# A change to a kernel

A Trainium2 kernel in raw Bass for eight cores. Each change is traced through the code before it is run; then its result is given, and at the end why.

## The reference

~~~python
import jax, jax.numpy as jnp
from jax import lax
import numpy as np
D_MODEL = 1024
BATCH = 8
SEQ = 4096
DEPTH = 1
HEAD_DIM = 128
HEADS_PER_GROUP = 4
DILATED_GROUPS = ((128, 1), (512, 4), (2048, 16))
N_GROUPS = 3
N_ATTN_HEADS = N_GROUPS * HEADS_PER_GROUP
ATTN_WIDTH = N_ATTN_HEADS * HEAD_DIM
ATTN_OUT_WIDTH = HEADS_PER_GROUP * HEAD_DIM
BLOCK = 128
CONV_WIDTH = D_MODEL
CONV_K = 3
D_FF = 4 * D_MODEL
N_MOD = 6
IN_COLS = 3 * ATTN_WIDTH + 3 * CONV_WIDTH + 2 * D_MODEL
EPS = 1e-6
NEG_INF = -1e30
kernel_name = "hybrid_dilated_attn_shortconv_gated_block"
def rmsnorm(x, g):
    xf = x.astype(jnp.float32)
    y = xf * lax.rsqrt(jnp.mean(xf * xf, axis=-1, keepdims=True) + EPS)
    return (y * g.astype(jnp.float32)).astype(x.dtype)
def alibi_slopes(n):
    return 2.0 ** (-8.0 * jnp.arange(1, n + 1, dtype=jnp.float32) / n)
def dilated_window_attention(q, k, v, window, dilation, slopes):
    B, S, H, E = q.shape
    n_win = window // dilation
    span = dilation * BLOCK
    s_pad = -(-S // span) * span
    L = s_pad // dilation
    nb = L // BLOCK
    def to_blocks(t):
        t = jnp.pad(t, ((0, 0), (0, s_pad - S), (0, 0), (0, 0)))
        t = t.reshape(B, L, dilation, H, E).transpose(0, 2, 1, 3, 4)
        return t.reshape(B, dilation, nb, BLOCK, H, E)
    def with_prev(t):
        prev = jnp.concatenate([jnp.zeros_like(t[:, :, :1]), t[:, :, :-1]], axis=2)
        return jnp.concatenate([prev, t], axis=3)
    qb = to_blocks(q)
    kw = with_prev(to_blocks(k))
    vw = with_prev(to_blocks(v))
    scores = jnp.einsum('brnqhe,brnkhe->brnhqk', qb, kw,
                        preferred_element_type=jnp.float32) * (E ** -0.5)
    qi = jnp.arange(BLOCK)[:, None]
    kj = jnp.arange(2 * BLOCK)[None, :]
    delta = BLOCK + qi - kj
    in_window = (delta >= 0) & (delta <= n_win)
    has_key = (jnp.arange(nb)[:, None, None] > 0) | (kj[None] >= BLOCK)
    mask = in_window[None] & has_key
    bias = -slopes[:, None, None] * (delta * dilation).astype(jnp.float32)
    scores = jnp.where(mask[:, None], scores + bias, NEG_INF)
    m = jnp.max(scores, axis=-1, keepdims=True)
    p = jnp.exp(scores - m)
    denom = jnp.sum(p, axis=-1, keepdims=True)
    o = jnp.einsum('brnhqk,brnkhe->brnqhe', p, vw.astype(jnp.float32))
    o = o / jnp.swapaxes(denom, 3, 4)
    lse = (m + jnp.log(denom))[..., 0]
    o = o.reshape(B, dilation, L, H, E).transpose(0, 2, 1, 3, 4).reshape(B, s_pad, H, E)[:, :S]
    lse = lse.transpose(0, 1, 2, 4, 3).reshape(B, dilation, L, H)
    lse = lse.transpose(0, 2, 1, 3).reshape(B, s_pad, H)[:, :S]
    return o, lse
def causal_short_conv(u, w):
    return lax.conv_general_dilated(
        u, w[:, None, :].astype(u.dtype), window_strides=(1,), padding=[(CONV_K - 1, 0)],
        dimension_numbers=('NWC', 'WIO', 'NWC'), feature_group_count=u.shape[-1])
def setup_inputs(seed: int = 0) -> dict:
    key = jax.random.key(seed)
    ks = jax.random.split(key, 16)
    f32 = jnp.float32
    nrm = lambda k, shape, s: jax.random.normal(k, shape, f32) * s
    return {
        "x": jax.random.normal(ks[0], (BATCH, SEQ, D_MODEL), f32),
        "c": jax.random.normal(ks[1], (BATCH, D_MODEL), f32),
        "w_ada": nrm(ks[2], (DEPTH, D_MODEL, N_MOD * D_MODEL), D_MODEL ** -0.5),
        "b_ada": nrm(ks[3], (DEPTH, N_MOD * D_MODEL), 0.01),
        "g_norm_mix": 1.0 + nrm(ks[4], (DEPTH, D_MODEL), 0.02),
        "w_in": nrm(ks[5], (DEPTH, D_MODEL, IN_COLS), D_MODEL ** -0.5),
        "b_gate": nrm(ks[6], (DEPTH, 2 * D_MODEL), 0.01),
        "conv_w": nrm(ks[7], (DEPTH, CONV_K, CONV_WIDTH), CONV_K ** -0.5),
        "w_branch_attn": nrm(ks[8], (DEPTH, ATTN_OUT_WIDTH, D_MODEL), ATTN_OUT_WIDTH ** -0.5),
        "w_branch_conv": nrm(ks[9], (DEPTH, CONV_WIDTH, D_MODEL), CONV_WIDTH ** -0.5),
        "w_out": nrm(ks[10], (DEPTH, D_MODEL, D_MODEL), D_MODEL ** -0.5),
        "g_norm_mlp": 1.0 + nrm(ks[11], (DEPTH, D_MODEL), 0.02),
        "w_mlp_in": nrm(ks[12], (DEPTH, D_MODEL, D_FF), D_MODEL ** -0.5),
        "w_mlp_out": nrm(ks[13], (DEPTH, D_FF, D_MODEL), D_FF ** -0.5),
        "g_norm_final": 1.0 + nrm(ks[14], (D_MODEL,), 0.02),
    }
def reference(x, c, w_ada, b_ada, g_norm_mix, w_in, b_gate, conv_w, w_branch_attn,
              w_branch_conv, w_out, g_norm_mlp, w_mlp_in, w_mlp_out, g_norm_final):
    B, S, D = x.shape
    slopes = alibi_slopes(N_ATTN_HEADS)
    widths = [ATTN_WIDTH] * 3 + [CONV_WIDTH] * 3 + [D_MODEL]
    split_pts = [int(s) for s in np.cumsum(widths)]
    c_act = jax.nn.silu(c)
    for l in range(DEPTH):
        mod = (c_act @ w_ada[l] + b_ada[l])[:, None, :]
        shift1, scale1, gate1, shift2, scale2, gate2 = jnp.split(mod, N_MOD, axis=-1)
        h = rmsnorm(x, g_norm_mix[l]) * (1.0 + scale1) + shift1
        proj = h @ w_in[l]
        q, k, v, cb, cc, cx, g_a, g_b = jnp.split(proj, split_pts, axis=-1)
        q = q.reshape(B, S, N_ATTN_HEADS, HEAD_DIM)
        k = k.reshape(B, S, N_ATTN_HEADS, HEAD_DIM)
        v = v.reshape(B, S, N_ATTN_HEADS, HEAD_DIM)
        outs, lses = [], []
        for gi, (window, dilation) in enumerate(DILATED_GROUPS):
            hs = slice(gi * HEADS_PER_GROUP, (gi + 1) * HEADS_PER_GROUP)
            o_g, lse_g = dilated_window_attention(q[:, :, hs], k[:, :, hs], v[:, :, hs],
                                                  window, dilation, slopes[hs])
            outs.append(o_g)
            lses.append(lse_g)
        w_grp = jax.nn.softmax(jnp.stack(lses), axis=0)
        o_attn = jnp.einsum('gbsh,gbshe->bshe', w_grp, jnp.stack(outs))
        y_attn = o_attn.reshape(B, S, ATTN_OUT_WIDTH).astype(x.dtype) @ w_branch_attn[l]
        u = causal_short_conv(cc * cx, conv_w[l])
        y_conv = (cb * u) @ w_branch_conv[l]
        ba, bb = jnp.split(b_gate[l], 2)
        merged = jax.nn.sigmoid(g_a + ba) * y_attn + jax.nn.sigmoid(g_b + bb) * y_conv
        x = x + gate1 * (merged @ w_out[l])
        h2 = rmsnorm(x, g_norm_mlp[l]) * (1.0 + scale2) + shift2
        x = x + gate2 * (jnp.square(jax.nn.relu(h2 @ w_mlp_in[l])) @ w_mlp_out[l])
    return rmsnorm(x, g_norm_final)
~~~

## The kernel

This version passes the check below. Parts that the changes do not touch are left out, as marked.

~~~python
import numpy as np
import concourse.bass as bass
import concourse.mybir as mybir
from concourse.alu_op_type import AluOpType as ALU
from concourse.bass_utils import run_bass_kernel_spmd
F32 = mybir.dt.float32
BF16 = mybir.dt.bfloat16
AF = mybir.ActivationFunctionType
D = 1024
S = 4096
NT = S // 128
KC = D // 128
DFF = 4096
IN_COLS = 9728
EPS = 1e-6
DIL = (1, 4, 16)
N_HEADS = 12
ENGS = ('pe', 'act', 'dve', 'pool', 'sp')
QSEMS = {'sp': 24, 'pool': 8, 'act': 8}
NEG = -30000.0
ROWB = 207 * 1024
CELL = 64
class Op:
    __slots__ = ('eng', 'fn', 'deps', 'is_dma', 'signal', 'rank', 'sem', 'cnt', 'prev', 'idx')
class Prog:
    def __init__(self):
        self.ops = {e: [] for e in ENGS}
        self.last = {}
        self.users = {}
        self.seen = {}
    def cells(self, a):
# ... lines 32 to 55 left out
        return got
    def add(self, eng, fn, reads=(), writes=(), rk=(), wk=(), is_dma=False, extra=()):
        op = Op()
        op.eng = eng
# ... lines 60 to 103 left out
    def emit(self, nc):
# ... lines 105 to 116 left out
        psem = {e: nc.alloc_semaphore('prog_' + e) for e in ('pe', 'act', 'dve', 'pool')}
        for q in ENGS:
# ... lines 119 to 121 left out
            sems = [nc.alloc_semaphore('dma_%s_%d' % (q, i)) for i in range(n_s)]
# ... lines 123 to 133 left out
        def emit_eng(e, E):
            known = {}
            def need(waits, d, pec):
# ... lines 137 to 143 left out
                k = id(key)
                if k not in waits or waits[k][1] < val:
                    waits[k] = (key, val)
            for op in prog.ops[e]:
# ... lines 148 to 151 left out
                if op.is_dma and op.prev is not None:
                    need(waits, op.prev, False)
                for k, (sem, val) in waits.items():
                    if known.get(k, 0) >= val:
# ... lines 156 to 167 left out
            def _(E):
                emit_eng('pe', E)
# ... lines 170 to 181 left out
class Builder:
    def __init__(self):
        nc = self.nc = bass.Bass('TRN2', target_bir_lowering=False)
        self.P = Prog()
        self.big = nc.alloc_sbuf_tensor('big', [128, ROWB // 4], F32)
        self.ps = [nc.alloc_psum_tensor('ps%d' % b, [128, 512], F32) for b in range(8)]
        self.stores = []
        self.bank = 0
    def din(self, name, shape, dt=F32):
        return self.nc.dram_tensor(name, list(shape), dt, kind='ExternalInput').ap()
    def dint(self, name, shape, dt):
        return self.nc.dram_tensor(name, list(shape), dt, kind='Internal').ap()
    def f32(self, kb, n, parts=128):
        o = int(kb * 1024)
        assert o % 64 == 0 and o + 4 * n <= ROWB, (kb, n)
        return self.big[0:parts, o // 4: o // 4 + n]
    def bf16(self, kb, n, parts=128):
        o = int(kb * 1024)
        assert o % 64 == 0 and o + 2 * n <= ROWB, (kb, n)
        return self.big[0:parts, o // 4: o // 4 + n // 2].bitcast(BF16)
    def psf(self, b):
        return self.ps[b][:, :]
    def psb(self, b):
        return self.ps[b][:, :].bitcast(BF16)
    def next_bank(self):
        b = self.bank % 8
        self.bank += 1
        return b
    def mm(self, out, lhsT, rhs, start, stop):
        return self.P.add('pe', lambda E: E.matmul(out, lhsT=lhsT, rhs=rhs, start=start, stop=stop),
                          reads=[lhsT, rhs], writes=[out])
    def tr(self, out, in_, identity):
        return self.P.add('pe', lambda E: E.transpose(out=out, in_=in_, identity=identity),
                          reads=[in_, identity], writes=[out])
    def act(self, out, in_, func, bias=None, scale=None, accum=None):
        kw = {}
        rd = [in_]
        wr = [out]
        if bias is not None:
            kw['bias'] = bias
            rd.append(bias)
        if scale is not None:
            kw['scale'] = scale
            if not isinstance(scale, float):
                rd.append(scale)
        if accum is not None:
            kw['accum_out'] = accum
            wr.append(accum)
        return self.P.add('act', lambda E: E.activation(out=out, in_=in_, func=func, **kw), reads=rd, writes=wr)
    def tt(self, eng, out, a, b, op):
        return self.P.add(eng, lambda E: E.tensor_tensor(out=out, in0=a, in1=b, op=op), reads=[a, b], writes=[out])
    def ts(self, eng, out, a, s1, s2, op0, op1=None):
        rd = [a] + [s for s in (s1, s2) if s is not None and not isinstance(s, float)]
        kw = {} if op1 is None else {'op1': op1}
        return self.P.add(eng, lambda E: E.tensor_scalar(out=out, in0=a, scalar1=s1, scalar2=s2, op0=op0, **kw),
                          reads=rd, writes=[out])
    def stt(self, eng, out, a, s, b, op0, op1):
        rd = [a, b] + ([] if isinstance(s, float) else [s])
        return self.P.add(eng, lambda E: E.scalar_tensor_tensor(out=out, in0=a, scalar=s, in1=b, op0=op0, op1=op1),
                          reads=rd, writes=[out])
    def cp(self, eng, out, a):
        return self.P.add(eng, lambda E: E.tensor_copy(out=out, in_=a), reads=[a], writes=[out])
    def memset(self, eng, out, v):
        return self.P.add(eng, lambda E: E.memset(out, v), writes=[out])
    def dma(self, q, out, in_, rk=(), wk=(), store=False, after=()):
        o = self.P.add(q, lambda E: E.dma_start(out=out, in_=in_), reads=[in_], writes=[out], rk=rk, wk=wk,
                       is_dma=True, extra=after)
        if store:
            self.stores.append(o)
        return o
    def load_cols(self, out, w, c0, n, after=()):
        return self.dma('pool', out, w[:, c0:c0 + n].rearrange('(k p) n -> p k n', p=128), after=after)
def front(B, io, C):
    P = B.P
    hT, idb, ones32, modc, onesc = C['hT'], C['idb'], C['ones32'], C['modc'], C['ones32'][:, 0:1]
    ring = [B.f32(68.5 + 8 * i, 2048) for i in range(3)]
    accm = B.f32(92.5, 2048)
    wv = [B.bf16(100.5 + 8 * i, 8 * 512).rearrange('p (k n) -> p k n', k=8) for i in range(3)]
    xt = [B.f32(k, D) for k in (124.5, 128.5, 140.5, 144.5, 156.5, 160.5)]
    xn = [B.bf16(172.5 + 2 * i, D) for i in range(4)]
    bb = B.f32(192.5, 512)
    junk = B.bf16(194.5, D)
    vst = [B.bf16(196.5 + i, 512) for i in range(6)]
    gst = B.f32(203.5, 512)
    id32 = B.f32(206, 128)
    n = {'x': 0, 'v': 0, 'st': 0, 'e': 0}
    def load_x(t):
        if t < 8:
            for i in range(4):
                r = t * 512 + i * 128
                B.dma('sp', xt[(t * 4 + i) % 6], io['x'][r:r + 128, :])
    B.dma('sp', C['c_sb'], io['ccol'])
    B.dma('sp', id32, io['ident'])
    load_x(0)
    def ada_load(p, k):
        B.dma('sp', ring[(p * 8 + k) % 3], io['w_ada'][k * 128:(k + 1) * 128, p * 2048:(p + 1) * 2048])
    def ada(p, k):
        w, c = ring[(p * 8 + k) % 3], C['cact'][:, k:k + 1]
        if k == 0:
            return B.ts('dve', accm, w, c, None, ALU.mult)
        return B.stt('dve', accm, w, c, accm, ALU.mult, ALU.add)
    for k in range(3):
        ada_load(0, k)
    B.dma('sp', C['bcol'], io['bcol'])
    B.dma('sp', C['gcol'], io['gcol'])
    B.dma('sp', C['bgate'], io['bgate'])
    B.dma('sp', C['convw'], io['convw'])
    B.cp('dve', idb, id32)
    B.memset('dve', C['onesb'], 1.0)
    B.memset('dve', ones32, 1.0)
    B.act(C['c_sig'], C['c_sb'], AF.Sigmoid)
    B.tt('dve', C['cact'], C['c_sb'], C['c_sig'], ALU.mult)
    def stats(t):
        st = C['stat'][t]
        tiles = [xt[(t * 4 + i) % 6] for i in range(4)]
        for i in range(4):
            B.act(junk, tiles[i], AF.Square, accum=st[:, i:i + 1])
        B.ts('dve', st[:, 0:4], st[:, 0:4], 1.0 / D, EPS, ALU.mult, ALU.add)
        B.act(st[:, 4:8], st[:, 0:4], AF.Sqrt)
        P.add('dve', lambda E: E.reciprocal(out=st[:, 8:12], in_=st[:, 4:8]), reads=[st[:, 4:8]],
              writes=[st[:, 8:12]])
        for i in range(4):
            B.ts('dve', xn[i], tiles[i], st[:, 8 + i:9 + i], None, ALU.mult)
    def flip(t, kp):
        b = B.next_bank()
        for kk in range(2):
            k = kp * 2 + kk
            for i in range(4):
                c0 = kk * 512 + i * 128
                B.tr(B.psb(b)[:, c0:c0 + 128], xn[i][:, k * 128:(k + 1) * 128], idb)
        if t == 0:
            B.act(hT[:, t, kp * 2:kp * 2 + 2, :], B.psb(b).rearrange('p (k t) -> p k t', k=2), AF.Copy)
            return
        for kk in range(2):
            k = kp * 2 + kk
            B.act(hT[:, t, k, :], B.psb(b)[:, kk * 512:(kk + 1) * 512], AF.Identity,
                  bias=modc[:, 8 + k:9 + k], scale=modc[:, k:k + 1])
    stats(0)
    for kp in range(4):
        flip(0, kp)
    for k in range(8):
        o = ada(0, k)
        if k + 3 < 8:
            ada_load(0, k + 3)
        if k == 1:
            B.load_cols(wv[0], io['w_in'], 3072, 512, after=[o])
        if k == 3:
            C['load_w'](0, after=[o])
    load_x(1)
    for p in (1, 2):
        B.load_cols(wv[p], io['w_in'], 3072 + p * 512, 512, after=[o])
    b = B.next_bank()
    pm = B.psf(b)
    for k in range(16):
        B.mm(pm[:, k:k + 1], accm[:, k * 128:(k + 1) * 128], onesc, True, True)
    B.tt('dve', modc[:, 8:16], pm[:, 0:8], C['bcol'][:, 0:8], ALU.add)
    B.tt('dve', modc[:, 0:8], pm[:, 8:16], C['bcol'][:, 8:16], ALU.add)
    B.stt('dve', modc[:, 0:8], modc[:, 0:8], 1.0, C['gcol'][:, 0:8], ALU.add, ALU.mult)
    for k in range(8):
        B.ts('dve', hT[:, 0, k, :], hT[:, 0, k, :], modc[:, k:k + 1], modc[:, 8 + k:9 + k], ALU.mult, ALU.add)
    def gate_rows(v, col0):
        for half in range(2):
            hs = slice(half * 512, (half + 1) * 512)
            b = B.next_bank()
            B.mm(B.psf(b), ones32, accm[:, col0 + half * 512:col0 + (half + 1) * 512], True, True)
            m0 = (2 if v == 0 else 5) * D + half * 512
            B.dma('sp', bb, io['b_ada'][0:1, m0:m0 + 512].partition_broadcast(128))
            B.tt('dve', gst, B.psf(b), bb, ALU.add)
            B.dma('sp', io['gbd'][v][:, hs], gst, wk=[('gbd', v, half)])
    def sums(col0):
        b = B.next_bank()
        for k in range(8):
            B.mm(B.psf(b)[:, k:k + 1], accm[:, col0 + k * 128:col0 + (k + 1) * 128], onesc, True, True)
        return B.psf(b)[:, 0:8]
    def end_pass(p):
        if p == 1:
            gate_rows(0, 0)
            B.tt('dve', modc[:, 24:32], sums(1024), C['bcol'][:, 24:32], ALU.add)
        else:
            B.tt('dve', modc[:, 16:24], sums(0), C['bcol'][:, 32:40], ALU.add)
            B.stt('dve', modc[:, 16:24], modc[:, 16:24], 1.0, C['gcol'][:, 8:16], ALU.add, ALU.mult)
            gate_rows(1, 1024)
    def value(t, g, i):
        b = B.next_bank()
        for k in range(8):
            B.mm(B.psf(b), hT[:, t, k, i * 128:(i + 1) * 128], wv[g][:, k, :], k == 0, k == 7)
        s = vst[n['v'] % 6]
        n['v'] += 1
        if n['v'] % 2:
            B.cp('dve', s, B.psf(b))
        else:
            B.act(s, B.psf(b), AF.Copy)
        r = t * 512 + i * 128
        B.dma('sp', io['vd'][g][r:r + 128, :], s, wk=[('vd', g, t, i)])
    late = [(p, k) for p in (1, 2) for k in range(8)]
    for p, k in late[:3]:
        ada_load(p, k)
    done = 0
    for t in range(8):
        groups = [(g, i) for g in range(3) for i in range(4)]
        for q, (g, i) in enumerate(groups):
            value(t, g, i)
            if q == 3 and t < 7:
                stats(t + 1)
                load_x(t + 2)
            if q == 4:
                C['load_v0'](t)
            if q in (5, 6) and t < 7:
                if done < 16 and not (t == 0 and q == 5):
                    p, k = late[done]
                    ada(p, k)
                    if done + 3 < 16:
                        ada_load(*late[done + 3])
                    done += 1
                    if k == 7:
                        end_pass(p)
            if q == 1 and 1 <= t and done < 16:
                p, k = late[done]
                ada(p, k)
                if done + 3 < 16:
                    ada_load(*late[done + 3])
                done += 1
                if k == 7:
                    end_pass(p)
            if q >= 8 and t < 7:
                flip(t + 1, q - 8)
        for u in C['qk'](0, t):
            u(B.next_bank)
        if t >= 2:
            B.dma('sp', io['hTd'][t], hT[:, t], wk=[('hTd', t)])
    assert done == 16, done
class Attention:
    def __init__(self, B, io, C):
        self.B, self.io, self.C = B, io, C
        self.acc = B.f32(100.5, 2 * S).rearrange('p (c t) -> p c t', c=2)
        self.q = [B.bf16(132.5, S), B.bf16(140.5, S)]
        self.k = [B.bf16(148.5, S), B.bf16(156.5, S)]
        self.v = [B.bf16(164.5 + 8 * i, S).rearrange('p (b e) -> p b e', b=32) for i in range(2)]
        self.w = [B.bf16(182.5 + 4 * i, 8 * 256).rearrange('p (k m n) -> p k m n', k=8, m=2) for i in range(2)]
        self.bias = [B.f32(190.5 + 2 * i, 512) for i in range(2)]
        self.sb = [B.f32(194.5 + 2 * i, 512) for i in range(3)]
        self.p = [B.bf16(200.5 + i, 512) for i in range(3)]
        self.heads = [(0, 0), (0, 2), (0, 1)] + [(j, g) for j in range(1, 4) for g in (2, 1, 0)]
        self.fill = 0
    def fill_bank(self):
        self.fill += 1
        return 5 + self.fill % 3
    def load_w(self, hi, after=()):
        j, g = self.heads[hi]
        for m in range(2):
            self.B.load_cols(self.w[hi % 2][:, :, m, :], self.io['w_in'], m * 1536 + (4 * g + j) * 128, 128, after)
    def load_bias(self, hi):
        j, g = self.heads[hi]
        self.B.dma('sp', self.bias[hi % 2], self.io['abias'][4 * g + j])
    def load_v0(self, t):
        src = self.io['vd'][0][t * 512:(t + 1) * 512, 0:128].rearrange('(n p) e -> p n e', p=128)
        self.B.dma('sp', self.v[0][:, 4 * t:4 * t + 4, :], src, rk=[('vd', 0, t, i) for i in range(4)])
    def load_v(self, hi):
        j, g = self.heads[hi]
        d = DIL[g]
        nb = 32 // d
        dst = self.v[hi % 2].rearrange('p (r n) e -> p r n e', r=d)
        src = self.io['vd'][g][:, j * 128:(j + 1) * 128].rearrange('(n p r) e -> p r n e', p=128, r=d)
        rk = [('vd', g, t, i) for t in range(8) for i in range(4)]
        if d == 4:
            for r in range(d):
                self.B.dma('sp', dst[:, r], src[:, r], rk=rk)
        else:
            for n in range(nb if d == 16 else 1):
                if d == 16:
                    self.B.dma('sp', dst[:, :, n, :], src[:, :, n, :], rk=rk)
                else:
                    self.B.dma('sp', dst[:, 0], src[:, 0], rk=rk)
    def qk(self, hi, t, kdve=False):
        B = self.B
        j, g = self.heads[hi]
        d = DIL[g]
        ws = hi % 2
        def unit(m):
            def u(bank):
                b = bank()
                for k in range(8):
                    B.mm(B.psf(b), self.w[ws][:, k, m, :], self.C['hT'][:, t, k, :], k == 0, k == 7)
                src = B.psf(b).rearrange('p (m r) -> p r m', r=d)
                dst = (self.q, self.k)[m][ws].rearrange('p (r l) -> p r l', r=d)
                dst = dst[:, :, t * (512 // d):(t + 1) * (512 // d)]
                if m == 0:
                    B.act(dst, src, AF.Copy, scale=float(128 ** -0.5))
                elif kdve:
                    B.cp('dve', dst, src)
                else:
                    B.act(dst, src, AF.Copy)
            return u
        return [unit(0), unit(1)]
# ... lines 476 to 479 left out
    def scores(self, hi, pm):
        B = self.B
        j, g = self.heads[hi]
        nb = 32 // DIL[g]
        ws = hi % 2
        qb = self.order(g)[pm]
# ... lines 486 to 489 left out
        if s0 == 0:
            B.mm(sc[:, 0:128], k(qb - 1), q(qb), True, True)
        B.mm(sc[:, 128:384], k(qb), q(qb, 2), True, True)
        B.mm(sc[:, 384:512], k(qb + 1), q(qb + 1), True, True)
        v = slice(s0 * 128, 512)
        B.tt('dve', self.sb[s][:, v], sc[:, v], self.bias[ws][:, v], ALU.add)
        B.act(self.p[s][:, v], self.sb[s][:, v], AF.Exp)
    def pv(self, hi, pm):
        B = self.B
        j, g = self.heads[hi]
        d = DIL[g]
        nb = 32 // d
        v = self.v[hi % 2]
        qb = self.order(g)[pm]
        s0 = 1 if qb % nb == 0 else 0
        gp = hi * 16 + pm
        pb = B.psf(3 + gp % 2)
        p = self.p[gp % 3]
        p4 = p.rearrange('p (b t q) -> p b t q', b=2, t=2)
        ones = self.C['onesb']
        B.mm(pb[:, 0:256], v[:, qb, :], p[:, 128:384], True, False)
        if s0 == 0:
            B.mm(pb[:, 0:128], v[:, qb - 1, :], p[:, 0:128], False, False)
        B.mm(pb[:, 128:256], v[:, qb + 1, :], p[:, 384:512], False, True)
        if s0 == 0:
            B.mm(pb[:, 256:512], ones, p4[:, :, 0, :], True, False)
            B.mm(pb[:, 256:512], ones, p4[:, :, 1, :], False, True)
        else:
            B.mm(pb[:, 256:512], ones, p4[:, :, 1, :], True, False)
            B.mm(pb[:, 384:512], ones, p[:, 256:384], False, True)
        r, m = divmod(qb, nb)
        st = r + d * 128 * m
        av = self.acc[:, :, st: st + 255 * d + 1: d]
        pvv = pb.rearrange('p (c t) -> p c t', c=2)
        if hi % 3 == 0:
            B.act(av, pvv, AF.Copy)
        else:
            B.tt('dve', av, pvv, av, ALU.add)
    def finalize(self, j, p0, p1):
        B = self.B
        for p in range(p0, p1):
            sl = slice(p * 512, (p + 1) * 512)
            den = self.acc[:, 1, sl]
            B.act(den, den, AF.Ln)
            B.act(den, den, AF.Exp, scale=-1.0)
            B.tt('dve', self.C['oT'][:, j, sl], self.acc[:, 0, sl], den, ALU.mult)
    def run(self, last_fill):
        pre = self.C['precast']
        for hi in range(12):
            j, g = self.heads[hi]
            if hi == 0:
                self.load_w(1)
                self.load_bias(0)
            if hi + 1 < 12:
                self.load_bias(hi + 1)
                self.load_v(hi + 1)
                units = [u for t in range(8) for u in self.qk(hi + 1, t, hi % 3 == 0)]
            else:
                units = last_fill()
            if hi + 2 < 12:
                self.load_w(hi + 2)
            for _ in range(8):
                if pre:
                    pre.pop(0)()
            self.scores(hi, 0)
            self.scores(hi, 1)
            ui = 0
            for pm in range(16):
                if pm + 2 < 16:
                    self.scores(hi, pm + 2)
                tgt = ((pm + 1) * len(units) + 15) // 16
                while ui < tgt:
                    units[ui](self.fill_bank)
                    ui += 1
                self.pv(hi, pm)
                if hi % 3 == 2:
                    if g == 0 and pm % 2 == 1:
                        self.finalize(j, pm // 2, pm // 2 + 1)
                    if g == 1 and pm % 4 == 3:
                        self.finalize(j, pm // 4 * 2, pm // 4 * 2 + 2)
        assert not pre
class Tail:
    def __init__(self, B, io, C):
        self.B, self.io, self.C = B, io, C
        self.wc = [B.bf16(k, 8 * 384).rearrange('p (k m n) -> p k m n', k=8, m=3) for k in (180.5, 20.5, 26.5)]
        self.hc = [B.bf16(4.5 + 8 * i, 8 * 512).rearrange('p (k t) -> p k t', k=8) for i in range(2)]
        self.yT = B.bf16(40.5, 8 * 512).rearrange('p (k t) -> p k t', k=8)
        self.ccs = [B.f32(k, 512) for k in (48.5, 203.5)]
        self.ub = [B.f32(50.5 + 2 * i, 512) for i in range(2)]
        self.z = [B.f32(54.5 + 2.0625 * i, 514) for i in range(2)]
        g0 = (132.5, 148.5, 164.5)
        self.wg = [B.bf16(k, 28 * 128).rearrange('p (k n) -> p k n', k=28) for k in g0]
        self.wo = B.bf16(100.5, 8 * D).rearrange('p (k n) -> p k n', k=8)
        self.mrg = B.bf16(116.5, 8 * 512).rearrange('p (k t) -> p k t', k=8)
        self.h2s = B.bf16(124.5, 8 * 512).rearrange('p (k t) -> p k t', k=8)
        self.xt = [B.f32(k, D) for k in (139.5, 143.5, 155.5, 159.5)]
        self.xn = [B.bf16(171.5 + 2 * i, D) for i in range(4)]
        self.sa = [B.f32(32.5 + 2 * i, 512) for i in range(2)]
        self.sb = [B.f32(186.5 + 2 * i, 512) for i in range(2)]
        self.tm = [B.f32(36.5 + 2 * i, 512) for i in range(2)]
        self.g1b = B.f32(190.5, D)
        self.junk = B.bf16(196.5, D)
        at = (58.625, 20.5, 48.5, 4.5, 12.5, 40.5, 28.5, 180.5)
        self.w1 = [B.bf16(k, 8 * 512).rearrange('p (k n) -> p k n', k=8) for k in at]
        at = (100.5, 108.5, 116.5, 124.5, 132.5, 140.5, 148.5, 156.5)
        self.w2 = [B.bf16(k, 4 * D).rearrange('p (a n) -> p a n', a=4) for k in at]
        self.fT = B.bf16(68.5, 32 * 512).rearrange('p (j t) -> p j t', j=32)
        self.h2 = [B.bf16(k, 8 * 512).rearrange('p (k t) -> p k t', k=8) for k in (199.0, 164.5)]
        self.xo = [B.f32(172.5 + 4 * i, D) for i in range(2)]
        self.gfb = B.f32(36.5, D)
        self.g2b = B.f32(190.5, D)
        self.rl = [B.f32(k, 512) for k in (56.5, 188.5)]
        self.n = {'conv': 0, 'gate': 0, 'tm': 0, 'st': 0, 'rl': 0, 'cl': 0, 'gl': 0}
        self.carry = C['carry']
# ... lines 604 to 609 left out
    def load_gate(self):
# ... lines 611 to 613 left out
        self.n['gl'] += 1
        self.B.dma('sp', self.wg[i % 3], self.io['wgb'][i % 8], rk=[('wgb', i % 8, m) for m in range(4)])
    def load_h(self, t):
        if 2 <= t < 8:
            self.B.dma('sp', self.hc[t % 2], self.io['hTd'][t], rk=[('hTd', t)])
    def load_x(self, t):
        for i in range(4):
            r = t * 512 + i * 128
            self.B.dma('sp', self.xt[i], self.io['x'][r:r + 128, :])
    def load_w1(self, j):
        self.B.dma('sp', self.w1[j], self.io['w1b'][:, j * 512:(j + 1) * 512].rearrange('(k p) n -> p k n', p=128),
                   rk=[('w1b', k) for k in range(8)])
    def load_w2(self, j):
        self.B.dma('sp', self.w2[j], self.io['w2b'][j * 512:(j + 1) * 512, :].rearrange('(a p) n -> p a n', p=128),
                   rk=[('w2b', j)])
    def conv_units(self, t):
        B, C = self.B, self.C
        units = []
        for c in range(8):
            def first(bank, c=c):
                s = self.n['conv'] % 2
                w = self.wc[self.n['conv'] % 3]
# ... lines 636 to 638 left out
                B.act(self.ccs[s], B.psf(b), AF.Copy)
            def second(bank, c=c):
                s = self.n['conv'] % 2
                w = self.wc[self.n['conv'] % 3]
# ... lines 643 to 652 left out
                if t < 7:
                    B.cp('pool', cr, z[:, 512:514])
            def third(bank, c=c):
                s = self.n['conv'] % 2
                w = self.wc[self.n['conv'] % 3]
# ... lines 658 to 668 left out
    def gate(self, t, f):
        B, C = self.B, self.C
# ... lines 671 to 674 left out
        ts = slice(t * 512, (t + 1) * 512)
        for k0, bias, dst in ((12, C['bgate'][:, f:f + 1], self.sa[s]), (20, C['bgate'][:, 8 + f:9 + f], self.sb[s])):
# ... lines 677 to 689 left out
        self.load_gate()
    def square(self, src, col):
        self.B.act(self.junk, src, AF.Square, accum=col)
    def rstd(self, st, n):
        B = self.B
# ... lines 695 to 700 left out
        st = self.C['stat'][self.n['st'] % 32]
        self.n['st'] += 1
        return st
    def out(self, t, i):
        B = self.B
        x = self.xt[i]
        for half in range(2):
# ... lines 708 to 724 left out
    def flip(self, t):
        B, C = self.B, self.C
        for kp in range(4):
            b = B.next_bank()
            for kk in range(2):
                k = kp * 2 + kk
                for i in range(4):
                    c0 = kk * 512 + i * 128
                    B.tr(B.psb(b)[:, c0:c0 + 128], self.xn[i][:, k * 128:(k + 1) * 128], C['idb'])
            for kk in range(2):
                k = kp * 2 + kk
                B.act(self.h2s[:, k, :], B.psb(b)[:, kk * 512:(kk + 1) * 512], AF.Identity,
                      bias=C['modc'][:, 24 + k:25 + k], scale=C['modc'][:, 16 + k:17 + k])
        B.dma('sp', self.io['h2d'][t], self.h2s, wk=[('h2d', t)])
    def load_h2(self, t):
        if t < 8:
            self.B.dma('sp', self.h2[t % 2], self.io['h2d'][t], rk=[('h2d', t)])
    def mlp_in(self, t, j):
        B = self.B
# ... lines 744 to 755 left out
    def mlp_out(self, t, i):
        B = self.B
        q = t * 4 + i
        x = self.xo[q % 2]
        for half in range(2):
# ... lines 761 to 768 left out
        st = self.next_stat()
# ... lines 770 to 782 left out
    def run(self):
        B, io = self.B, self.io
        B.dma('sp', self.g1b, io['gbd'][0], rk=[('gbd', 0, 0), ('gbd', 0, 1)])
        for k in range(8):
            B.dma('pool', self.wo[:, k, :], io['w_out'][k * 128:(k + 1) * 128, :])
        self.load_w1(0)
        for f in range(8):
            self.gate(0, f)
        for t in range(1, 8):
            self.load_x(t - 1)
            for u in self.conv_units(t):
                u(B.next_bank)
            if t == 7:
                self.load_h2(0)
                for j in (3, 1, 2):
                    self.load_w1(j)
            for i in range(4):
                self.out(t - 1, i)
            if t < 7:
                self.load_h(t + 1)
            for f in range(8):
                self.gate(t, f)
                if f == 1:
                    self.flip(t - 1)
        self.load_x(7)
        for j in (4, 5, 6, 7):
            self.load_w1(j)
        for j in range(4):
            self.mlp_in(0, j)
        for i in range(4):
            self.out(7, i)
        for j in range(4, 8):
            self.mlp_in(0, j)
        self.flip(7)
        for j in range(8):
            self.load_w2(j)
        B.dma('sp', self.g2b, io['gbd'][1], rk=[('gbd', 1, 0), ('gbd', 1, 1)])
        B.dma('sp', self.gfb, io['gvec'][0:1, 2 * D:3 * D].partition_broadcast(128))
        self.load_xo(0)
        self.load_xo(1)
        for j in range(8, 32):
            self.mlp_in(0, j)
        for t in range(8):
            self.load_h2(t + 1)
            if t:
                for j in range(32):
                    self.mlp_in(t, j)
            for i in range(4):
                self.mlp_out(t, i)
def build_program():
    B = Builder()
    io = {}
    for name, shape in (('x', [S, D]), ('ccol', [128, 8]), ('w_ada', [D, 6 * D]), ('b_ada', [1, 6 * D]),
                        ('gvec', [1, 3 * D]), ('bcol', [128, 48]), ('gcol', [128, 24]), ('w_in', [D, IN_COLS]), ('bgate', [128, 16]), ('convw', [128, 24]),
                        ('w_ba', [512, D]), ('w_bc', [D, D]), ('w_out', [D, D]), ('w1', [D, DFF]),
                        ('w2', [DFF, D]), ('abias', [N_HEADS, 128, 512]), ('ident', [128, 128])):
        io[name] = B.din(name, shape)
    io['out'] = B.nc.dram_tensor('out', [S, D], F32, kind='ExternalOutput').ap()
    for name, shape, dt in (('x1s', [S, D], F32), ('gbd', [2, 128, D], F32), ('w1b', [D, DFF], BF16),
                            ('w2b', [DFF, D], BF16), ('vd', [3, S, 512], BF16), ('hTd', [8, 128, 8, 512], BF16),
                            ('h2d', [8, 128, 8, 512], BF16), ('wcb', [8, 128, 8, 3, 128], BF16),
                            ('wgb', [8, 128, 28, 128], BF16)):
        io[name] = B.dint(name, shape, dt)
    C = {}
    C['idb'] = B.bf16(0, 128)
    C['onesb'] = B.bf16(0.25, 128)
    C['ones32'] = B.f32(0.5, 128)
    C['modc'] = B.f32(1, 32)
    C['bgate'] = B.f32(1.125, 16)
    C['convw'] = B.f32(1.1875, 24)
# ... lines 853 to 861 left out
    pre = []
    def cast(out, in_, wk):
        pre.append(lambda: B.dma('pool', out, in_, wk=wk))
    def cols(w, c0, n=128):
        return w[:, c0:c0 + n].rearrange('(k p) n -> p k n', p=128)
    for c in range(8):
        for m in range(3):
            cast(io['wcb'][c][:, :, m, :], cols(io['w_in'], 4608 + m * 1024 + c * 128), [('wcb', c, m)])
    for f in range(8):
        cast(io['wgb'][f][:, 0:4, :], cols(io['w_ba'], f * 128), [('wgb', f, 0)])
        cast(io['wgb'][f][:, 4:12, :], cols(io['w_bc'], f * 128), [('wgb', f, 1)])
        for m in range(2):
            cast(io['wgb'][f][:, 12 + 8 * m:20 + 8 * m, :], cols(io['w_in'], 7680 + m * 1024 + f * 128),
                 [('wgb', f, 2 + m)])
    for k in range(8):
        cast(io['w1b'][k * 128:(k + 1) * 128, :], io['w1'][k * 128:(k + 1) * 128, :], [('w1b', k)])
    for k in range(8):
        cast(io['w2b'][k * 512:(k + 1) * 512, :].rearrange('(a p) n -> p a n', p=128),
             io['w2'][k * 512:(k + 1) * 512, :].rearrange('(a p) n -> p a n', p=128), [('w2b', k)])
    C['precast'] = pre
    att = Attention(B, io, C)
    C['load_w'], C['load_v0'], C['qk'] = att.load_w, att.load_v0, att.qk
    front(B, io, C)
    tail = Tail(B, io, C)
    att.run(tail.before)
    tail.run()
    B.P.add('sp', None, extra=B.stores)
    B.P.emit(B.nc)
    return B.nc
def _alibi_bias_table():
    slopes = 2.0 ** (-8.0 * np.arange(1, N_HEADS + 1, dtype=np.float64) / N_HEADS)
    kj = np.arange(128)[:, None]
    qi = np.arange(128)[None, :]
    tab = np.zeros((N_HEADS, 128, 4, 128), np.float32)
# ... lines 896 to 936 left out
_CACHE = {}
# ... lines 938 to 946 left out
~~~

## The check

Each version is built for the chip and then run in the instruction-level simulator with its race detector on. The run must end, and the outputs must be finite and agree with the reference within bounds. A version can fail by a data race, a semaphore race, a deadlock, NaN or inf, wrong values, a read of memory that it has not written, or a refusal by the build. The simulator fills memory that was never written with NaN and refuses most reads of bytes that still belong to an earlier tile. The race detector takes semaphore waits and drains, with what follows from them, as order. Queue order serves between TensorE's matmuls and transposes, except in the row-tile case below; on another engine it does not order a compute instruction's write after an earlier compute instruction's read, whatever the distance. It also counts as data races, when nothing orders them, two engines on one PSUM bank and 32-partition quadrant, reads included; two matmuls from different row tiles of one tiling mode into one bank and quadrant; and two Pool instructions in which different Q7 cores both read or both write the same 16 partitions, the cores being counted from each operand's start partition. A wait on an engine's compute instruction covers its earlier compute instructions. Most reads of SBUF or PSUM bytes last written under another tensor's name are refused, padding included.

## Change 1, to the kernel above

~~~diff
--- before.py
+++ after.py
@@ -259,12 +259,11 @@
     wv = [B.bf16(100.5 + 8 * i, 8 * 512).rearrange('p (k n) -> p k n', k=8) for i in range(3)]
     xt = [B.f32(k, D) for k in (124.5, 128.5, 140.5, 144.5, 156.5, 160.5)]
     xn = [B.bf16(172.5 + 2 * i, D) for i in range(4)]
-    bb = B.f32(192.5, 512)
-    junk = B.bf16(194.5, D)
-    vst = [B.bf16(196.5 + i, 512) for i in range(6)]
-    gst = B.f32(203.5, 512)
-    id32 = B.f32(206, 128)
-    n = {'x': 0, 'v': 0, 'st': 0, 'e': 0}
+    bb = [B.f32(190.5 + 2 * i, 512) for i in range(2)]
+    junk = B.bf16(180.5, D)
+    vst = [B.bf16(194.5 + 4 * i, 2048).rearrange('p (j i e) -> p j i e', j=4, i=4) for i in range(3)]
+    id32 = B.f32(206.5, 128)
+    n = {'v': 0, 'g': 0}
     def load_x(t):
         if t < 8:
             for i in range(4):
@@ -280,8 +279,18 @@
         if k == 0:
             return B.ts('dve', accm, w, c, None, ALU.mult)
         return B.stt('dve', accm, w, c, accm, ALU.mult, ALU.add)
-    for k in range(3):
-        ada_load(0, k)
+    def ada_half(h, k):
+        w = ring[k % 3][:, h * 1024:(h + 1) * 1024]
+        B.dma('sp', w, io['w_ada'][k * 128:(k + 1) * 128, h * 1024:(h + 1) * 1024])
+    def sum_half(h, k):
+        hs = slice(h * 1024, (h + 1) * 1024)
+        w, c = ring[k % 3][:, hs], C['cact'][:, k:k + 1]
+        if k == 0:
+            return B.ts('dve', accm[:, hs], w, c, None, ALU.mult)
+        return B.stt('dve', accm[:, hs], w, c, accm[:, hs], ALU.mult, ALU.add)
+    pieces = [(h, k) for h in range(2) for k in range(8)]
+    for h, k in pieces[:3]:
+        ada_half(h, k)
     B.dma('sp', C['bcol'], io['bcol'])
     B.dma('sp', C['gcol'], io['gcol'])
     B.dma('sp', C['bgate'], io['bgate'])
@@ -319,97 +328,128 @@
     stats(0)
     for kp in range(4):
         flip(0, kp)
-    for k in range(8):
-        o = ada(0, k)
-        if k + 3 < 8:
-            ada_load(0, k + 3)
-        if k == 1:
+    b = B.next_bank()
+    pm = B.psf(b)
+    for q, (h, k) in enumerate(pieces):
+        o = sum_half(h, k)
+        if q + 3 < 16:
+            ada_half(*pieces[q + 3])
+        if q == 3:
             B.load_cols(wv[0], io['w_in'], 3072, 512, after=[o])
-        if k == 3:
+        if q == 7:
             C['load_w'](0, after=[o])
+        if k == 7:
+            for c in range(8):
+                B.mm(pm[:, h * 8 + c:h * 8 + c + 1], accm[:, (h * 8 + c) * 128:(h * 8 + c + 1) * 128], onesc,
+                     True, True)
+            if h == 0:
+                B.tt('dve', modc[:, 8:16], pm[:, 0:8], C['bcol'][:, 0:8], ALU.add)
     load_x(1)
     for p in (1, 2):
         B.load_cols(wv[p], io['w_in'], 3072 + p * 512, 512, after=[o])
-    b = B.next_bank()
-    pm = B.psf(b)
-    for k in range(16):
-        B.mm(pm[:, k:k + 1], accm[:, k * 128:(k + 1) * 128], onesc, True, True)
-    B.tt('dve', modc[:, 8:16], pm[:, 0:8], C['bcol'][:, 0:8], ALU.add)
     B.tt('dve', modc[:, 0:8], pm[:, 8:16], C['bcol'][:, 8:16], ALU.add)
     B.stt('dve', modc[:, 0:8], modc[:, 0:8], 1.0, C['gcol'][:, 0:8], ALU.add, ALU.mult)
     for k in range(8):
         B.ts('dve', hT[:, 0, k, :], hT[:, 0, k, :], modc[:, k:k + 1], modc[:, 8 + k:9 + k], ALU.mult, ALU.add)
-    def gate_rows(v, col0):
+    def gate_load(v):
+        for half in range(2):
+            m0 = (2 if v == 0 else 5) * D + half * 512
+            B.dma('sp', bb[half], io['b_ada'][0:1, m0:m0 + 512].partition_broadcast(128))
+    def gate_rows(v, col0, bank):
         for half in range(2):
             hs = slice(half * 512, (half + 1) * 512)
-            b = B.next_bank()
+            b = bank()
             B.mm(B.psf(b), ones32, accm[:, col0 + half * 512:col0 + (half + 1) * 512], True, True)
-            m0 = (2 if v == 0 else 5) * D + half * 512
-            B.dma('sp', bb, io['b_ada'][0:1, m0:m0 + 512].partition_broadcast(128))
-            B.tt('dve', gst, B.psf(b), bb, ALU.add)
-            B.dma('sp', io['gbd'][v][:, hs], gst, wk=[('gbd', v, half)])
-    def sums(col0):
-        b = B.next_bank()
+            B.tt('dve', bb[half], B.psf(b), bb[half], ALU.add)
+            B.dma('sp', io['gbd'][v][:, hs], bb[half], wk=[('gbd', v, half)])
+    def sums(col0, bank):
+        b = bank()
         for k in range(8):
             B.mm(B.psf(b)[:, k:k + 1], accm[:, col0 + k * 128:col0 + (k + 1) * 128], onesc, True, True)
         return B.psf(b)[:, 0:8]
-    def end_pass(p):
+    def end_pass(p, bank):
         if p == 1:
-            gate_rows(0, 0)
-            B.tt('dve', modc[:, 24:32], sums(1024), C['bcol'][:, 24:32], ALU.add)
+            gate_rows(0, 0, bank)
+            B.tt('dve', modc[:, 24:32], sums(1024, bank), C['bcol'][:, 24:32], ALU.add)
         else:
-            B.tt('dve', modc[:, 16:24], sums(0), C['bcol'][:, 32:40], ALU.add)
+            B.tt('dve', modc[:, 16:24], sums(0, bank), C['bcol'][:, 32:40], ALU.add)
             B.stt('dve', modc[:, 16:24], modc[:, 16:24], 1.0, C['gcol'][:, 8:16], ALU.add, ALU.mult)
-            gate_rows(1, 1024)
+            gate_rows(1, 1024, bank)
+    def late_piece(q):
+        p, k = 1 + q // 8, q % 8
+        def piece(bank):
+            if k == 0:
+                gate_load(p - 1)
+            ada(p, k)
+            if q + 3 < 16:
+                ada_load(1 + (q + 3) // 8, (q + 3) % 8)
+            if k == 7:
+                end_pass(p, bank)
+                if p == 2:
+                    C['load_bias'](1)
+        return piece
+    late = C['late']
+    late += [late_piece(q) for q in range(16)]
     def value(t, g, i):
         b = B.next_bank()
+        at = slice(i * 128, (i + 1) * 128) if g == 0 else slice(i, 512, 4)
         for k in range(8):
-            B.mm(B.psf(b), hT[:, t, k, i * 128:(i + 1) * 128], wv[g][:, k, :], k == 0, k == 7)
-        s = vst[n['v'] % 6]
+            B.mm(B.psf(b), hT[:, t, k, at], wv[g][:, k, :], k == 0, k == 7)
+        s = vst[n['g'] % 3]
+        src = B.psf(b).rearrange('p (j e) -> p j e', j=4)
         n['v'] += 1
         if n['v'] % 2:
-            B.cp('dve', s, B.psf(b))
+            B.cp('dve', s[:, :, i, :], src)
         else:
-            B.act(s, B.psf(b), AF.Copy)
-        r = t * 512 + i * 128
-        B.dma('sp', io['vd'][g][r:r + 128, :], s, wk=[('vd', g, t, i)])
-    late = [(p, k) for p in (1, 2) for k in range(8)]
-    for p, k in late[:3]:
-        ada_load(p, k)
-    done = 0
+            B.act(s[:, :, i, :], src, AF.Copy)
+        if i < 3:
+            return
+        n['g'] += 1
+        if g < 2:
+            dst = io['vd'][4 * g:4 * g + 4, :, 4 * t:4 * t + 4, :].rearrange('j p i e -> p j (i e)')
+            B.dma('sp', dst, s.rearrange('p j i e -> p j (i e)'), wk=[('vd', g, t)])
+            return
+        for a in range(4):
+            c = t // 4 * 16 + a * 4
+            dst = io['vd'][8:12, t % 4 * 32:t % 4 * 32 + 32, c:c + 4, :].rearrange('j p i e -> p j (i e)')
+            B.dma('sp', dst, s[a:128:4].rearrange('p j i e -> p j (i e)'), wk=[('vd', 2, t, a)])
+    work = []
     for t in range(8):
-        groups = [(g, i) for g in range(3) for i in range(4)]
-        for q, (g, i) in enumerate(groups):
-            value(t, g, i)
-            if q == 3 and t < 7:
+        v = [[(t, g, i) for i in range(4)] for g in range(3)]
+        work.append((t, 'v', v[0]))
+        work.append((t, 'q', None))
+        work.append((t, 'v', v[1]))
+        work.append((t, 'v', v[2]))
+    work = work[0:3] + work[4:6] + work[3:4] + work[6:]
+    ready = 0
+    for t, kind, items in work:
+        if kind == 'q':
+            us = C['qk'](0, t)
+            for u in us:
+                u(B.next_bank)
+            if t >= 2:
+                B.dma('sp', io['hTd'][t], hT[:, t], wk=[('hTd', t)])
+            if t == 0:
+                stats(1)
+                load_x(2)
+                for kp in range(4):
+                    flip(1, kp)
+                for q in range(3):
+                    ada_load(1, q)
+            continue
+        for i, it in enumerate(items):
+            value(*it)
+            g = it[1]
+            if t >= 1 and g == 1 and i == 0 and t < 7:
                 stats(t + 1)
                 load_x(t + 2)
-            if q == 4:
-                C['load_v0'](t)
-            if q in (5, 6) and t < 7:
-                if done < 16 and not (t == 0 and q == 5):
-                    p, k = late[done]
-                    ada(p, k)
-                    if done + 3 < 16:
-                        ada_load(*late[done + 3])
-                    done += 1
-                    if k == 7:
-                        end_pass(p)
-            if q == 1 and 1 <= t and done < 16:
-                p, k = late[done]
-                ada(p, k)
-                if done + 3 < 16:
-                    ada_load(*late[done + 3])
-                done += 1
-                if k == 7:
-                    end_pass(p)
-            if q >= 8 and t < 7:
-                flip(t + 1, q - 8)
-        for u in C['qk'](0, t):
-            u(B.next_bank)
-        if t >= 2:
-            B.dma('sp', io['hTd'][t], hT[:, t], wk=[('hTd', t)])
-    assert done == 16, done
+            if t >= 1 and g == 2 and t < 7:
+                flip(t + 1, i)
+            if t >= 1 and g == 0 and i == 1:
+                late.pop(0)(B.next_bank)
+        if items[0][1] == 0:
+            C['load_v0'](t)
+    C['load_bias'](0)
 class Attention:
     def __init__(self, B, io, C):
         self.B, self.io, self.C = B, io, C
@@ -434,24 +474,11 @@
         j, g = self.heads[hi]
         self.B.dma('sp', self.bias[hi % 2], self.io['abias'][4 * g + j])
     def load_v0(self, t):
-        src = self.io['vd'][0][t * 512:(t + 1) * 512, 0:128].rearrange('(n p) e -> p n e', p=128)
-        self.B.dma('sp', self.v[0][:, 4 * t:4 * t + 4, :], src, rk=[('vd', 0, t, i) for i in range(4)])
+        self.B.dma('sp', self.v[0][:, 4 * t:4 * t + 4, :], self.io['vd'][0][:, 4 * t:4 * t + 4, :], rk=[('vd', 0, t)])
     def load_v(self, hi):
         j, g = self.heads[hi]
-        d = DIL[g]
-        nb = 32 // d
-        dst = self.v[hi % 2].rearrange('p (r n) e -> p r n e', r=d)
-        src = self.io['vd'][g][:, j * 128:(j + 1) * 128].rearrange('(n p r) e -> p r n e', p=128, r=d)
-        rk = [('vd', g, t, i) for t in range(8) for i in range(4)]
-        if d == 4:
-            for r in range(d):
-                self.B.dma('sp', dst[:, r], src[:, r], rk=rk)
-        else:
-            for n in range(nb if d == 16 else 1):
-                if d == 16:
-                    self.B.dma('sp', dst[:, :, n, :], src[:, :, n, :], rk=rk)
-                else:
-                    self.B.dma('sp', dst[:, 0], src[:, 0], rk=rk)
+        rk = [('vd', g, t) for t in range(8)] if g < 2 else [('vd', 2, t, a) for t in range(8) for a in range(4)]
+        self.B.dma('sp', self.v[hi % 2], self.io['vd'][4 * g + j], rk=rk)
     def qk(self, hi, t, kdve=False):
         B = self.B
         j, g = self.heads[hi]
@@ -499,7 +526,7 @@
         j, g = self.heads[hi]
         d = DIL[g]
         nb = 32 // d
-        v = self.v[hi % 2]
+        v = (lambda q: self.v[hi % 2][:, q % nb * d + q // nb, :])
         qb = self.order(g)[pm]
         s0 = 1 if qb % nb == 0 else 0
         gp = hi * 16 + pm
@@ -507,10 +534,10 @@
         p = self.p[gp % 3]
         p4 = p.rearrange('p (b t q) -> p b t q', b=2, t=2)
         ones = self.C['onesb']
-        B.mm(pb[:, 0:256], v[:, qb, :], p[:, 128:384], True, False)
+        B.mm(pb[:, 0:256], v(qb), p[:, 128:384], True, False)
         if s0 == 0:
-            B.mm(pb[:, 0:128], v[:, qb - 1, :], p[:, 0:128], False, False)
-        B.mm(pb[:, 128:256], v[:, qb + 1, :], p[:, 384:512], False, True)
+            B.mm(pb[:, 0:128], v(qb - 1), p[:, 0:128], False, False)
+        B.mm(pb[:, 128:256], v(qb + 1), p[:, 384:512], False, True)
         if s0 == 0:
             B.mm(pb[:, 256:512], ones, p4[:, :, 0, :], True, False)
             B.mm(pb[:, 256:512], ones, p4[:, :, 1, :], False, True)
@@ -534,21 +561,21 @@
             B.act(den, den, AF.Exp, scale=-1.0)
             B.tt('dve', self.C['oT'][:, j, sl], self.acc[:, 0, sl], den, ALU.mult)
     def run(self, last_fill):
-        pre = self.C['precast']
+        pre, late = self.C['precast'], self.C['late']
         for hi in range(12):
             j, g = self.heads[hi]
             if hi == 0:
                 self.load_w(1)
-                self.load_bias(0)
             if hi + 1 < 12:
-                self.load_bias(hi + 1)
+                if hi:
+                    self.load_bias(hi + 1)
                 self.load_v(hi + 1)
                 units = [u for t in range(8) for u in self.qk(hi + 1, t, hi % 3 == 0)]
             else:
                 units = last_fill()
             if hi + 2 < 12:
                 self.load_w(hi + 2)
-            for _ in range(8):
+            for _ in range(6):
                 if pre:
                     pre.pop(0)()
             self.scores(hi, 0)
@@ -562,12 +589,14 @@
                     units[ui](self.fill_bank)
                     ui += 1
                 self.pv(hi, pm)
+                if late and pm % 2 == 1 and pm < 15:
+                    late.pop(0)(self.fill_bank)
                 if hi % 3 == 2:
                     if g == 0 and pm % 2 == 1:
                         self.finalize(j, pm // 2, pm // 2 + 1)
                     if g == 1 and pm % 4 == 3:
                         self.finalize(j, pm // 4 * 2, pm // 4 * 2 + 2)
-        assert not pre
+        assert not pre and not late
 class Tail:
     def __init__(self, B, io, C):
         self.B, self.io, self.C = B, io, C
@@ -620,6 +649,17 @@
         for i in range(4):
             r = t * 512 + i * 128
             self.B.dma('sp', self.xt[i], self.io['x'][r:r + 128, :])
+    def cast_mlp(self, n):
+        B, io = self.B, self.io
+        for k in (n, n + 1):
+            if k < 8:
+                r = slice(k * 128, (k + 1) * 128)
+                B.dma('pool', io['w1b'][r, :], io['w1'][r, :], wk=[('w1b', k)])
+            k -= 4
+            if 0 <= k < 8:
+                r = slice(k * 512, (k + 1) * 512)
+                B.dma('pool', io['w2b'][r, :].rearrange('(a p) n -> p a n', p=128),
+                      io['w2'][r, :].rearrange('(a p) n -> p a n', p=128), wk=[('w2b', k)])
     def load_w1(self, j):
         self.B.dma('sp', self.w1[j], self.io['w1b'][:, j * 512:(j + 1) * 512].rearrange('(k p) n -> p k n', p=128),
                    rk=[('w1b', k) for k in range(8)])
@@ -785,7 +825,6 @@
         B.dma('sp', self.g1b, io['gbd'][0], rk=[('gbd', 0, 0), ('gbd', 0, 1)])
         for k in range(8):
             B.dma('pool', self.wo[:, k, :], io['w_out'][k * 128:(k + 1) * 128, :])
-        self.load_w1(0)
         for f in range(8):
             self.gate(0, f)
         for t in range(1, 8):
@@ -794,8 +833,9 @@
                 u(B.next_bank)
             if t == 7:
                 self.load_h2(0)
-                for j in (3, 1, 2):
+                for j in (0, 3, 1, 2):
                     self.load_w1(j)
+            self.cast_mlp(2 * (t - 1))
             for i in range(4):
                 self.out(t - 1, i)
             if t < 7:
@@ -839,7 +879,7 @@
         io[name] = B.din(name, shape)
     io['out'] = B.nc.dram_tensor('out', [S, D], F32, kind='ExternalOutput').ap()
     for name, shape, dt in (('x1s', [S, D], F32), ('gbd', [2, 128, D], F32), ('w1b', [D, DFF], BF16),
-                            ('w2b', [DFF, D], BF16), ('vd', [3, S, 512], BF16), ('hTd', [8, 128, 8, 512], BF16),
+                            ('w2b', [DFF, D], BF16), ('vd', [12, 128, 32, 128], BF16), ('hTd', [8, 128, 8, 512], BF16),
                             ('h2d', [8, 128, 8, 512], BF16), ('wcb', [8, 128, 8, 3, 128], BF16),
                             ('wgb', [8, 128, 28, 128], BF16)):
         io[name] = B.dint(name, shape, dt)
@@ -873,14 +913,10 @@
         for m in range(2):
             cast(io['wgb'][f][:, 12 + 8 * m:20 + 8 * m, :], cols(io['w_in'], 7680 + m * 1024 + f * 128),
                  [('wgb', f, 2 + m)])
-    for k in range(8):
-        cast(io['w1b'][k * 128:(k + 1) * 128, :], io['w1'][k * 128:(k + 1) * 128, :], [('w1b', k)])
-    for k in range(8):
-        cast(io['w2b'][k * 512:(k + 1) * 512, :].rearrange('(a p) n -> p a n', p=128),
-             io['w2'][k * 512:(k + 1) * 512, :].rearrange('(a p) n -> p a n', p=128), [('w2b', k)])
     C['precast'] = pre
     att = Attention(B, io, C)
-    C['load_w'], C['load_v0'], C['qk'] = att.load_w, att.load_v0, att.qk
+    C['load_w'], C['load_v0'], C['qk'], C['load_bias'] = att.load_w, att.load_v0, att.qk, att.load_bias
+    C['late'] = []
     front(B, io, C)
     tail = Tail(B, io, C)
     att.run(tail.before)
~~~

### Trace

1. Hunks in order.
 - `front` buffers: `bb` becomes two 2 KiB tiles at 190.5 and 192.5. `junk` moves to 180.5. `vst` becomes three 4 KiB tiles at 194.5, 198.5 and 202.5. `id32` moves to 206.5. `gst` goes.
 - Pass 0 of the ada sums is cut into halves (`ada_half`, `sum_half`, `pieces`), all in one PSUM bank `pm`.
 - `gate_load` is separated from `gate_rows`. `late_piece` closures go into `C['late']`, and the last of them calls `load_bias(1)`.
 - `value` uses token steps of 4 for g = 1, 2. `vd` becomes [12,128,32,128], with new store patterns and keys.
 - The tile loop becomes the `work` list and ends with `load_bias(0)`.
 - `load_v0`, `load_v` and `pv` use the new block index.
 - `run`: `load_bias(0)` is removed, `load_bias(hi + 1)` runs only if `hi`, there are six precasts per head, and late pieces are popped at odd pm.
 - Tail: `cast_mlp` casts w1/w2, and `load_w1(0)` moves to t == 7.

2. Space. `id32` starts at 206.5 × 1024 = 211456 and needs 512 bytes, so it ends at 211968 = 207 × 1024 = `ROWB`. The assert uses `<=`, and 211456 is a multiple of 64. `vst` ends at 206.5 exactly. `junk` at 180.5 ends at 182.5, where `self.w` starts. These fit.

3. Pass 0. Pieces run (0,0)..(0,7),(1,0)..(1,7), with ring slot k % 3. At q = 0, piece 3 is loaded into `ring[0]` columns 0:1024 after `sum_half(0,0)`. Piece 8 is (1,0) in `ring[0]`, columns 1024:2048, and piece 7 is `ring[1]`. `sum_half` and `ada_half` index the same columns, so the data agree.
 Does the DVE read of `pm[:, 0:8]` meet the later matmuls into `pm[:, 8:16]` of the same bank? Those matmuls read `accm` columns written by `sum_half(1, 7)`, a DVE instruction after that read. The wait for it covers earlier DVE work, so the two are ordered.

4. Value layout. For g = 1, d = 4 and nb = 8: block i of tile t holds tokens 512t + 4m + i, stored at index 4t + i. `pv` reads `q % nb * d + q // nb`, which for qb = 8r + n is 4n + r. With n = t and r = i these match.
 For g = 2: row m = 4l + a gives token 512t + 16l + 4a + i, residue 4a + i. The destination is index (t // 4)·16 + 4a + i and partitions (t % 4)·32 + l. `pv` reads n·16 + r. They match. `s[a:128:4]` steps partitions in dim 0 of a DMA source, 32 rows, equal to the destination's count. For g = 0, nb = 32 and d = 1, so the index is qb.
 Keys: the stores write `('vd', g, t)` or `('vd', 2, t, a)`, and `load_v` and `load_v0` read exactly these. The stationary operand `hT[:, t, k, i:512:4]` has 128 columns at a free-dim step, with dim 0 unchanged.

5. Work order. The list is t0: v0, q, v1; then t1: v0, q; then t0 v2; then t1 v1, v2; then tiles 2 to 7 in sequence. `flip(1, ·)` is issued at t0's 'q', before t1's v0 reads `hT[:, 1]`. `stats(2)` comes at t = 1, g = 1, and `flip(2, ·)` at t = 1, g = 2, before t = 2. The last is `flip(7, ·)` at t = 6. Each read follows its writer.

6. Late pieces: how many run in `front`? The only pop there is `if t >= 1 and g == 0 and i == 1`, once for each t = 1..7. That is 7 pieces, q = 0..6. Nine remain, q = 7..15.
 In `run`, `pm % 2 == 1 and pm < 15` gives pm = 1, 3, 5, 7, 9, 11, 13, seven per head. Head 0 takes q = 7..13 and head 1 takes q = 14 at pm = 1 and q = 15 at pm = 3. The assert `not late` holds at the end.

7. Do the late pieces' buffers outlive `front` safely? `ring` is 68.5–92.5 and `accm` 92.5–100.5. Attention's listed buffers begin at 100.5. The address of `oT` is in lines left out; its first printed write is in `finalize` at hi = 2, after q = 15. No fault is shown there.
 `bb` is different. `bb = [B.f32(190.5 + 2 * i, 512) ...]` and `self.bias = [B.f32(190.5 + 2 * i, 512) ...]` are the same bytes: `bb[0]` is `bias[0]` and `bb[1]` is `bias[1]`.

8. Running those bytes by hand.
 - q = 0 (t = 1): `gate_load(0)` fills `bb[0]` and `bb[1]` with b_ada columns of gate 1.
 - End of `front`: `C['load_bias'](0)` writes the ALiBi table over `bias[0]` = `bb[0]`. The b_ada half is gone unread, because the pass's `gate_rows` is in q = 7.
 - hi = 0, after scores 0..3 and pv(0,0), pv(0,1): q = 7 runs `end_pass(1)`, then `gate_rows(0, ...)`: `B.tt('dve', bb[0], B.psf(b), bb[0], ALU.add)`. The result is the gate sum plus the bias table, with the table's mask entries, and it is stored to `gbd[0]` half 0. The tail loads that as `g1b`.
 Could dependency tracking save it? Tracking orders the accesses as issued; it cannot restore overwritten bytes. Nothing reloads b_ada between.

9. The scores suffer as well. After q = 7, `bias[0]` holds table plus gate. At pm = 3, q = 8 has k == 0 and `gate_load(1)` writes b_ada over both slots. From then `scores(0, pm)` for later pm adds `self.bias[0]`, which holds values of scale 0.01 and no mask.
 For head 1, `run` skips `load_bias(hi + 1)` at hi = 0, and `load_bias(1)` sits in q = 15, which runs at hi = 1, pm = 3. By then scores(1, 0) to scores(1, 5) have read `bias[1]` holding b_ada. Causal and window masks are missing from those blocks. And q = 15 calls `gate_rows(1, 1024, ...)` before that load; `load_bias(2)`, issued at the start of hi = 1, has already put head 2's table in `bias[0]`, so gate 2 half 0 is spoiled too, and head 2's own table is overwritten by the sum.

10. Is the failure finite, or NaN? All these bytes have been written. Without a mask, `Exp` sees scores of modest size plus gate-sized values, and the denominators stay positive, so `Ln` is finite. The tainted gates reach about 30000 in size; x then grows large, but its square in fp32 stays far from overflow and the norms rescale it. Gate 2 multiplies and the final norm rescales again. Finite but wrong is the expected outcome. No written-bits or unwritten-memory problem arises.

11. Races on those bytes. The DMA loads, DVE adds and stores go through `B.dma` and `B.tt`, which declare reads and writes to `add`. The tracker's body is left out, so nothing more is claimed. PSUM for late pieces comes from `fill_bank`, banks 5–7, the same pool as the fill units, with `fill` incremented each time.

12. The remaining hunks. `pre` has 24 + 32 = 56 casts; 6 × 12 = 72 pops, so it empties at hi = 9, before the last head's fill. `cast_mlp(0..12)` covers w1b k = 0..7 for t = 1..4 and w2b k = 0..7 for t = 3..6, ahead of the `load_w1` calls at t = 7 and the later `load_w2`. `C['late']` and `C['load_bias']` are set before `front`.

13. Weighing. The layout, PSUM and key changes close. The alias of `bb` with `bias` does not: it is certain on every schedule, and it spoils gate 1, gate 2 and the masks of the first heads. The run should build and end, with finite outputs far outside the bounds.

Verdict before the run: it gives wrong values (chance of passing: 4 in 100).

### Result

The version gave wrong values.

~~~text
output 0 (8, 4096, 1024): relative error 1.413e+00 (under 2e-2 is asked for); farthest at (4, 1443, 390): -8.851818084716797 for 6.316844940185547
~~~

## Trying a fix

Steps 7 to 9 found it: `bb` shares 190.5–194.5 with `self.bias`, and `load_bias(1)` waits inside piece 15, after scores(1, 0) to scores(1, 5). Missing masks and spoiled gates give finite values with relative error 1.413e+00, such as -8.85 for 6.32 at (4, 1443, 390).

~~~diff
--- before.py
+++ after.py
@@ -260,5 +260,5 @@
     xt = [B.f32(k, D) for k in (124.5, 128.5, 140.5, 144.5, 156.5, 160.5)]
     xn = [B.bf16(172.5 + 2 * i, D) for i in range(4)]
-    bb = [B.f32(190.5 + 2 * i, 512) for i in range(2)]
+    bb = [B.f32(k, 512) for k in (180.5, 203.5)]
     junk = B.bf16(180.5, D)
     vst = [B.bf16(194.5 + 4 * i, 2048).rearrange('p (j i e) -> p j i e', j=4, i=4) for i in range(3)]
@@ -379,5 +379,5 @@
         p, k = 1 + q // 8, q % 8
         def piece(bank):
-            if k == 0:
+            if k == 7:
                 gate_load(p - 1)
             ada(p, k)
@@ -386,6 +386,4 @@
             if k == 7:
                 end_pass(p, bank)
-                if p == 2:
-                    C['load_bias'](1)
         return piece
     late = C['late']
@@ -568,6 +566,5 @@
                 self.load_w(1)
             if hi + 1 < 12:
-                if hi:
-                    self.load_bias(hi + 1)
+                self.load_bias(hi + 1)
                 self.load_v(hi + 1)
                 units = [u for t in range(8) for u in self.qk(hi + 1, t, hi % 3 == 0)]
~~~

Each `gate_load` now runs in pieces 7 and 15, both inside attention. By then `junk` (180.5) and `vst[2]` (202.5–206.5) are finished, and the printed attention buffers leave 180.5–182.5 and 203.5–207 free. Bias tables stay whole, and head 1's table loads before its scores. The remaining risks are a left-out buffer on those bytes and a fault in the new value layout that the wrong values hid; both seem small. Chance of passing: 88 in 100.

The patched version passed the check.

The pass bears out the move of `bb`, the later `gate_load` and the loading of head 1's bias table at the start of head 0 as a group; no run tested one alone, and the patched version was not run on a chip. The patch cures the fault and keeps the change. It gives up the lead of seven pieces between each b_ada load and its use. By the printed code, pass 2 could keep its load at k == 0, since piece 8 already runs in attention; that was not run.

## Why change 1 failed

The rule is from the code: a later write to a slot replaces the data still needed there, and ordering the accesses as issued cannot restore it. A scratch buffer may share an address only with buffers that are idle from its load to its last read.

Before the change, `bb` at 192.5 lay on the same bytes as the second bias slot. It was protected because it was loaded just before each use and finished in `front`, ahead of both bias loads in `run`. A chip would compute the same wrong data flow (not run).

The trace in hindsight. The cause was reached. Steps 7 and 8 decided it, and step 9 found the second fault, head 1's late table load, which the patched version also removes.

The deciding counts hold: 7 pieces in `front`, 7 in head 0, 2 in head 1. Step 10's gates of "about 30000" lean on the printed `NEG` and on table lines that are left out. Step 11 leaves the tracker body unclaimed. The result settles step 10's doubt between finite and NaN in favour of finite. The pass of the patched version supports step 13's finding that the layout, PSUM and key changes close.

To carry over. When work is moved from one phase into a later one in a kernel with hand-set addresses, check each scratch buffer of the moved work, from its load to its last read, against every buffer of the later phase at the same address.
